# A change to a kernel

A Trainium2 kernel in raw Bass. Each change is traced through the code before it is run; then its result is given, and at the end why.

## The inputs

From the reference program:

~~~python
D_MODEL = 1024
BATCH = 1
SEQ = 256
DEPTH = 1
D_MIX = D_MODEL
D_CONV = D_MIX // 2
D_ATTN = D_MIX - D_CONV
CONV_WIDTH = 3
ATTN_HEADS = 8
HEAD_DIM = D_ATTN // ATTN_HEADS
MOBA_BLOCK = 256
MOBA_TOPK = 3
Q_CHUNK = 128
D_PROJ = 3 * D_CONV + 3 * D_ATTN
PEER_HEADS = 8
PEER_NKEYS = 128
PEER_N = PEER_NKEYS * PEER_NKEYS
PEER_DKEY = 256
PEER_TOPK = 16
PEER_CHUNK = 128
EPS = 1e-6
NEG = -1e30
kernel_name = "hymba_conv_moba_peer_block"
_drawn_inputs = setup_inputs
def setup_inputs(seed: int = 0) -> dict:
    key = jax.random.key(seed)
    ks = jax.random.split(key, 16)
    f32 = jnp.float32
    nrm = lambda k, shape, sc: jax.random.normal(k, shape, f32) * sc
    gain = lambda k, n: 1.0 + 0.02 * jax.random.normal(k, (DEPTH, n), f32)
    return {
        "x": jax.random.normal(ks[0], (BATCH, SEQ, D_MODEL), f32),
        "norm_mix_g": gain(ks[1], D_MODEL),
        "w_in": nrm(ks[2], (DEPTH, D_MODEL, D_PROJ), D_MODEL ** -0.5),
        "conv_w": nrm(ks[3], (DEPTH, CONV_WIDTH, D_CONV), CONV_WIDTH ** -0.5),
        "norm_conv_out_g": gain(ks[4], D_CONV),
        "norm_attn_out_g": gain(ks[5], D_ATTN),
        "w_out": nrm(ks[6], (DEPTH, D_MIX, D_MODEL), D_MIX ** -0.5),
        "norm_ffn_g": gain(ks[7], D_MODEL),
        "peer_w_query": nrm(ks[8], (DEPTH, D_MODEL, PEER_HEADS * PEER_DKEY), D_MODEL ** -0.5),
        "peer_sub_keys1": nrm(ks[9], (DEPTH, PEER_HEADS, PEER_NKEYS, PEER_DKEY // 2), (PEER_DKEY // 2) ** -0.5),
        "peer_sub_keys2": nrm(ks[10], (DEPTH, PEER_HEADS, PEER_NKEYS, PEER_DKEY // 2), (PEER_DKEY // 2) ** -0.5),
        "peer_down": nrm(ks[11], (DEPTH, PEER_N, D_MODEL), D_MODEL ** -0.5),
        "peer_up": nrm(ks[12], (DEPTH, PEER_N, D_MODEL), 0.5),
        "final_norm_g": 1.0 + 0.02 * jax.random.normal(ks[13], (D_MODEL,), f32),
    }
def setup_inputs(seed=0):
    import zlib
    import numpy as np
    out = dict(_drawn_inputs(seed))
    spreads = {}
    factors = {}
    for name, (base, spread) in spreads.items():
        noise = np.random.default_rng([zlib.crc32(name.encode()), seed]).standard_normal(out[name].shape)
        drawn = base * np.exp(spread * noise) if base else spread * noise
        out[name] = __import__('jax').numpy.asarray(drawn.astype(out[name].dtype))
    for name, factor in factors.items():
        out[name] = (out[name] * factor).astype(out[name].dtype)
    return out
~~~

## The kernel

This version passes the check below. Parts that the changes do not touch are left out, as marked.

~~~python
import concourse.bass as bass
from concourse import mybir
from contextlib import ExitStack
P = 128
T = 256
TT = T // P
D = 1024
KC = D // P
HEADS, HD = 8, 64
NKEYS = 128
PH, TOPK = 8, 16
EPS = 1e-6
# ... lines 13 to 57 stand in the diff
    ctx = ExitStack()
    with ctx:
        def sb(name, shape, dt=f32):
            return ctx.enter_context(nc.sbuf_tensor(name, shape, dt))
        def sem(name):
            return ctx.enter_context(nc.semaphore(name))
# ... lines 64 to 68 left out
        act_hi = sb("act_hi", [P, KC, T], f32r)
        act_lo = sb("act_lo", [P, KC, T], f32r)
# ... lines 71 to 74 left out
        ident = sb("ident", [P, P])
        iota = sb("iota", [P, P])
        cols = sb("cols", [P, 36])
        stats = sb("stats", [P, 48])
        def view(at, *shape):
            n = 1
            for s in shape:
                n *= s
            v = big[:, at:at + n]
            if len(shape) == 2:
                v = v.rearrange("p (a b) -> p a b", b=shape[1])
            if len(shape) == 3:
                v = v.rearrange("p (a b c) -> p a b c", b=shape[1], c=shape[2])
            return v
        qk_T = view(0, 8, T)
        v_sb = view(2048, TT, 512)
        mixer_T = view(3072, KC, T)
        mixed = view(5120, KC, T)
# ... lines 93 to 96 left out
        mask, ones = consts_front[:, 0:384], consts_front[:, 384:512]
        small = view(10240, 2048)
        query_T = view(12288, 16, T)
        c_gate = view(12288, 2, T)
        padded = view(12800, 2, T + 2)
# ... lines 102 to 109 stand in the diff
        square_x = view(24576, TT, D)
        x_mixed = view(28672, TT, D)
        x_sb = view(30720, TT, D)
# ... lines 113 to 127 stand in the diff
        sumsq = stats[:, 6:12].rearrange("p (a t) -> p a t", t=TT)
        neg_max = stats[:, 12:16].rearrange("p (a t) -> p a t", t=2)
        prob_sum = stats[:, 16:20].rearrange("p (a t) -> p a t", t=2)
        prob_inv = stats[:, 20:24].rearrange("p (a t) -> p a t", t=2)
        gate_sum = stats[:, 24:40]
        g_mix, g_out, g_ffn = cols[:, 0:8], cols[:, 8:16], cols[:, 16:24]
        conv_w = cols[:, 24:36].rearrange("p (c w) -> p c w", w=3)
        acc = ctx.enter_context(nc.psum_tensor("acc", [P, 4, 512], f32))
        proj = [ctx.enter_context(nc.psum_tensor(f"proj{b}", [P, 512], f32)) for b in range(2)]
        work = [ctx.enter_context(nc.psum_tensor(f"work{b}", [P, 512], f32)) for b in range(2)]
        def acc_view(k):
            return acc[:, k // 2, (k % 2) * T:(k % 2 + 1) * T]
        routed = [bank[:, :] for bank in work + proj]
        x_loaded = sem("x_loaded")
        consts_loaded = sem("consts_loaded")
        keys_loaded = sem("keys_loaded")
        gain_loaded = sem("gain_loaded")
        out_stored = sem("out_stored")
        raw_loaded = [sem(f"raw_loaded{s}") for s in range(RING)]
        hi_ready = sem("hi_ready")
        lo_by_pool = sem("lo_by_pool")
        lo_by_dve = sem("lo_by_dve")
        block_used = sem("block_used")
        proj_taken = sem("proj_taken")
        conv_taken = sem("conv_taken")
        act_step = sem("act_step")
        dve_step = sem("dve_step")
        pe_step = sem("pe_step")
        dve_ready = sem("dve_ready")
        scores_ready = sem("scores_ready")
        masked_ready = sem("masked_ready")
        exp_ready = sem("exp_ready")
        probs_ready = sem("probs_ready")
        turned_ready = sem("turned_ready")
        turned_taken = sem("turned_taken")
# ... lines 163 to 169 stand in the diff
        hot_ready = sem("hot_ready")
        hot_weighted = sem("hot_weighted")
        router_ready = sem("router_ready")
        router_act = sem("router_act")
        router_dve = sem("router_dve")
        w_ready = sem("w_ready")
        w_hi_ready = sem("w_hi_ready")
        w_lo_ready = sem("w_lo_ready")
        block = ctx.enter_context(nc.Block())
        def wait_low(eng, n):
            if split_by_pool(n):
                eng.wait_ge(lo_by_pool, pool_splits(n))
            else:
                eng.wait_ge(lo_by_dve, dve_splits(n))
        @block.sync
        def _(sp):
# ... lines 186 to 188 left out
            def refill(first, last, waits):
                with sp.Fori(0, (last - first) // RING) as r:
                    for s in range(RING):
                        semaphore, start, step = waits(s)
                        sp.wait_ge(semaphore, r * step + start)
                        load(r * RING + (first + s), s)
            def taking_turns(first):
                def waits(s):
                    n = first - RING + s
                    if s % 2 == 0:
                        return lo_by_pool, pool_splits(n), 2
                    return lo_by_dve, dve_splits(n), 2
                return waits
            for t in range(TT):
# ... lines 203 to 212 stand in the diff
            sp.wait_ge(router_ready, GROUPS)
            for s in (2, 3, 0, 1):
                load(PAIR0 + s if s >= 2 else PAIR0 + RING + s, s)
            for s in (2, 3):
                wait_low(sp, PAIR0 + s)
# ... lines 218 to 227 stand in the diff
        def _(pool):
            def split(n, s):
                pool.wait_ge(hi_ready, n + 1)
                pool.tensor_tensor(lo[:, s, :], raw[:, s, :], hi[:, s, :].bitcast(f32),
                                   ALU.subtract).then_inc(lo_by_pool, 1)
            def every_other(first, last):
                with pool.Fori(0, (last - first) // RING) as r:
                    for s in (0, 2):
                        split(r * RING + (first + s), s)
            def every(first, last):
                with pool.Fori(0, (last - first) // RING) as r:
                    for s in range(RING):
# ... lines 240 to 247 stand in the diff
                for s in range(RING):
                    pool.wait_ge(hot_ready, r * RING + (s + 1))
                    weight = picked_T[:, 2, bass.ds(r * (RING * QUAD) + s * QUAD, QUAD)]
                    pool.tensor_tensor(hot_i[:, s], hot_i[:, s],
                                       weight.unsqueeze(2).to_broadcast([P, QUAD, NKEYS]),
                                       ALU.mult).then_inc(hot_weighted, 1)
# ... lines 254 to 256 left out
        def _(act):
            def high(n, s, m=None):
                act.wait_ge(raw_loaded[s], 16 * (n // RING + 1) if m is None else m)
                act.activation(hi[:, s, :], raw[:, s, :], ACT.Copy).then_inc(hi_ready, 1)
            def highs(first, r, s):
                high(None, s, r * 16 + 16 * (first // RING + 1))
# ... lines 263 to 270 stand in the diff
            def transposed_high(gains, step):
# ... lines 272 to 285 stand in the diff
            high(2, 2)
            high(3, 3)
            act.wait_ge(consts_loaded, 64)
            transposed_high(g_mix, PE_TURNED)
            with act.Fori(0, (V0 - QK0) // RING) as r:
                for s in range(RING):
                    act.wait_ge(block_used, r * RING + (s + 1))
                    act.activation(qk_T[:, bass.ds(r * RING + s, 1), :], proj[s % 2][:, 0:T].unsqueeze(1),
                                   ACT.Copy).then_inc(proj_taken, 1)
# ... lines 295 to 300 left out
            for st in range(WOUT0 - CONV0):
# ... lines 302 to 318 left out
                if 2 <= st < HEADS + 2:
                    h = st - 2
                    act.wait_ge(turned_ready, h + 1)
                    if h >= 2:
                        act.wait_ge(head_ready, h - 1)
                    act.activation(probs_T[:, h % 2, :], acc[:, 2 + h % 2, 0:384], ACT.Copy
                                   ).then_inc(turned_taken, 1)
# ... lines 326 to 361 stand in the diff
                    act.wait_ge(block_used, r * RING + (DOWN0 + s + 1))
                    act.activation(experts[:, bass.ds(r * RING + s, 1), :], proj[s % 2][:, 0:T].unsqueeze(1),
                                   ACT.Gelu).then_inc(proj_taken, 1)
                    highs(DOWN0 + RING, r, s)
            for s in range(RING):
                i = EARLY - RING + s
                act.wait_ge(block_used, DOWN0 + i + 1)
                act.activation(experts[:, i, :], proj[s % 2][:, 0:T], ACT.Gelu).then_inc(proj_taken, 1)
                if s < 2:
                    high(PAIR0 + s, s)
            act.wait_ge(dve_ready, PICKED_SCORES)
# ... lines 373 to 391 left out
            with act.Fori(0, PAIRS // 2) as r:
                for b in range(2):
                    act.wait_ge(block_used, r * 4 + (PAIR0 + 2 * b + 1))
                    act.wait_ge(w_ready, r * 2 + (EARLY + b - 1))
                    act.activation(gelu_ring[:, b, :], proj[b][:, 0:T], ACT.Gelu).then_inc(proj_taken, 1)
                    highs(PAIR0 + RING, r, 2 * b)
                    act.wait_ge(block_used, r * 4 + (PAIR0 + 2 * b + 2))
                    weight_high(bass.ds(r * 2 + (b + 2), 1), b, r * 2 + (b + 3))
                    highs(PAIR0 + RING, r, 2 * b + 1)
            with act.Fori(0, EARLY // RING - 1) as r:
                for s in range(RING):
                    act.wait_ge(block_used, r * RING + (UP0 + s + 1))
                    weight_high(bass.ds(r * RING + (PAIRS + s + 2), 1), s % 2, r * RING + (PAIRS + s + 3))
                    highs(UP0 + RING, r, s)
            for s in range(2):
# ... lines 407 to 419 stand in the diff
            def link(done):
                chain[0] += 1
                done.then_inc(dve_step, 1)
                dve.wait_ge(dve_step, chain[0])
            def low(n, s):
                dve.wait_ge(hi_ready, n + 1)
                dve.tensor_tensor(lo[:, s, :], raw[:, s, :], hi[:, s, :].bitcast(f32),
                                  ALU.subtract).then_inc(lo_by_dve, 1)
            def scaled(source, step):
                dve.wait_ge(act_step, step)
                link(dve.reciprocal(rstd, stats[:, 2:4]))
# ... lines 431 to 442 stand in the diff
            scaled(x_sb, ACT_ROOT1)
# ... lines 444 to 451 stand in the diff
                n, c = CONV0 + st, st // 3
                if 1 <= st <= HEADS:
                    h = st - 1
                    b = h % 2
# ... lines 456 to 458 left out
                    dve.tensor_scalar(probs[:, b, P:384], probs[:, b, P:384], prob_inv[:, b, 1:2], None,
                                      ALU.mult).then_inc(probs_ready, 1)
                if st == WOUT0 - CONV0:
                    break
                if st % 3 == 1:
# ... lines 464 to 466 left out
                    done = dve.tensor_tensor(padded[:, b, 2:T + 2], proj[n % 2][:, 0:T], c_gate[:, b, :], ALU.mult)
# ... lines 468 to 489 left out
                    low(n + RING, n % RING)
            dve.wait_ge(pe_step, PE_NORMS)
            link(dve.tensor_scalar(rstd_rows[:, 0, :], work[0][:, 0:T], 1.0 / 512, EPS, ALU.mult, ALU.add))
            dve.tensor_scalar(rstd_rows[:, 1, :], work[1][:, 0:T], 1.0 / 512, EPS, ALU.mult,
# ... lines 494 to 524 stand in the diff
                done.then_inc(topk_step, 1)
                return taken[0]
            def top16(values, left, best, at, rows):
                first = [step(dve.max(best[:, h, 0:8], values[:, h, :])) for h in range(rows)]
                for h in range(rows):
                    dve.wait_ge(topk_step, first[h])
                    step(dve.max_index(at[:, h, 0:8], best[:, h, 0:8], values[:, h, :]))
                rest = []
                for h in range(rows):
                    rest.append(step(dve.match_replace(left[:, h, :], best[:, h, 0:8], values[:, h, :], LOWEST)))
                second = []
                for h in range(rows):
                    dve.wait_ge(topk_step, rest[h])
                    second.append(step(dve.max(best[:, h, 8:16], left[:, h, :])))
                for h in range(rows):
# ... lines 540 to 550 stand in the diff
                    halves[:, :, 1, :].unsqueeze(2).to_broadcast([P, PH, TOPK, TOPK]), ALU.add))
                best = picked[:, 2, t, :].rearrange("p (h k) -> p h k", k=TOPK)
                top16(pairs, pairs_left, best, pos.rearrange("p (h k) -> p h k", k=TOPK), PH)
                dve.tensor_scalar(pos_ab[:, 0, :], pos, 4, None, ALU.logical_shift_right)
# ... lines 555 to 610 left out
            with dve.Fori(0, PAIRS // 2) as r:
                for b in range(2):
                    dve.wait_ge(proj_taken, r * 2 + (28 + EARLY + b + 1))
                    row = experts[:, bass.ds(r * 2 + (EARLY + b), 1), :]
                    dve.tensor_tensor(row, row, gelu_ring[:, b, :].unsqueeze(1), ALU.mult).then_inc(w_ready, 1)
                    weight_low(bass.ds(r * 2 + (b + 2), 1), b, r * 2 + (b + 3))
                    low(r * RING + (PAIR0 + RING + 2 * b + 1), 2 * b + 1)
            with dve.Fori(0, EARLY // RING - 1) as r:
                for s in range(RING):
                    weight_low(bass.ds(r * RING + (PAIRS + s + 2), 1), s % 2, r * RING + (PAIRS + s + 3))
                    low(r * RING + (UP0 + RING + s), s)
# ... lines 622 to 646 stand in the diff
                            for half in range(width):
                                done = pe.matmul(target(t, half), left[:, part], right(r, half),
                                                 start=start and left is left_hi and r is hi,
                                                 stop=stop and left is left_lo)
                return done
            def transposes(step, seen):
                pe.wait_ge(dve_step, seen)
                for k in range(KC):
                    for t in range(TT):
                        done = pe.transpose(acc_view(k)[:, t * P:(t + 1) * P],
                                            x_scaled[:, t, k * P:(k + 1) * P], ident[:, :])
# ... lines 658 to 669 stand in the diff
                for c in range(2):
                    k = 2 * (n - V0) + c
                    done = token_product(act_hi[:, k, :], act_lo[:, k, :],
                                         lambda r, half: r[:, s, c * 512:(c + 1) * 512],
                                         lambda t, half: acc[:, t, :], 1, k == 0, k == KC - 1)
                done.then_inc(block_used, 1)
            for st in range(WOUT0 - CONV0):
# ... lines 677 to 687 left out
                if st < HEADS:
                    if st >= 2:
                        pe.wait_ge(masked_ready, st - 1)
                    rows = slice(HD * (st % 2), HD * (st % 2) + HD)
# ... lines 692 to 695 left out
                if 2 <= st < HEADS + 2:
# ... lines 697 to 700 left out
                    for b in range(3):
                        done = pe.transpose(acc[:, 2 + h % 2, b * P:(b + 1) * P],
                                            probs[:, h % 2, b * P:(b + 1) * P], ident[:, :])
                    done.then_inc(turned_ready, 1)
                if 3 <= st < HEADS + 3:
                    h = st - 3
                    pe.wait_ge(turned_taken, h + 1)
                    if h == 0:
                        pe.wait_ge(act_step, ACT_V)
                    if h >= 4 and h % 2 == 0:
                        pe.wait_ge(heads_taken, h // 2 - 1)
                    rows = slice(HD * (h % 2), HD * (h % 2) + HD)
                    target = acc[rows, (h // 2) % 2, :]
                    vh = v_sb[:, :, h * HD:(h + 1) * HD]
                    pe.matmul(target[:, 0:P], vh[:, 0, :], probs_T[:, h % 2, 0:P], start=True, stop=True)
# ... lines 716 to 766 stand in the diff
                    done = pe.transpose(work[c // 2][:, at * P:(at + 1) * P], picked[:, c, t, :], ident[:, :])
            done.then_inc(pe_step, 1)
            def router(s):
                for u in range(QUAD):
                    done = pe.matmul(routed[s][:, u * NKEYS:(u + 1) * NKEYS], hot_j[:, s, u, :], hot_i[:, s, u, :],
                                     start=True, stop=True)
                done.then_inc(router_ready, 1)
            for g in range(RING):
                pe.wait_ge(hot_weighted, g + 1)
                if g < 2:
                    pe.wait_ge(act_step, ACT_PICKED)
                else:
                    pe.wait_ge(proj_taken, 28 + EARLY)
                router(g)
            with pe.Fori(0, GROUPS // RING - 1) as r:
                for s in range(RING):
# ... lines 783 to 792 stand in the diff
                    pe.wait_ge(lo_by_pool, r * 2 + pool_splits(PAIR0 + 2 * b))
                    pe.wait_ge(proj_taken, r * 2 + (28 + EARLY + b - 1))
# ... lines 795 to 814 stand in the diff
def kernel(x, norm_mix_g, w_in, conv_w, norm_conv_out_g, norm_attn_out_g, w_out, norm_ffn_g, peer_w_query,
           peer_sub_keys1, peer_sub_keys2, peer_down, peer_up, final_norm_g):
    import numpy as np
    import concourse.bacc as bacc
    from concourse.bass_utils import run_bass_kernel_spmd
    w_in, w_out, wq = np.asarray(w_in)[0], np.asarray(w_out)[0], np.asarray(peer_w_query)[0]
    down, up = np.asarray(peer_down)[0], np.asarray(peer_up)[0]
    b_cols, c_cols, h_cols = (columns_of(w_in, 512 * g, 4) for g in range(3))
    down = down.reshape(NKEYS, NKEYS, KC, P).transpose(0, 3, 2, 1).reshape(NKEYS, P, D)
    up = up.reshape(NKEYS, NKEYS, D)
# ... lines 825 to 835 left out
    keys = np.stack([np.asarray(peer_sub_keys1)[0], np.asarray(peer_sub_keys2)[0]], axis=1)
    keys = np.ascontiguousarray(keys.transpose(3, 0, 1, 2).reshape(P, 2 * PH * NKEYS))
# ... lines 838 to 858 left out
~~~

## The check

Each version is built for the chip and then run in the instruction-level simulator with its race detector on. The run must end, and the outputs must be finite and agree with the reference within bounds. A version can fail by a data race, a semaphore race, a deadlock, NaN or inf, wrong values, a read of memory that it has not written, or a refusal by the build. The simulator fills memory that was never written with NaN and refuses most reads of bytes that still belong to an earlier tile.

## Change 1, to the kernel above

~~~diff
--- before.py
+++ after.py
@@ -13,45 +13,30 @@
 NEG = -1e30
 LOWEST = -3.4e38
 QK0, V0, CONV0, WOUT0, WQ0, DOWN0 = 0, 8, 12, 24, 32, 48
-EARLY = 40
+EARLY = 28
 PAIR0 = DOWN0 + EARLY
 PAIRS = NKEYS - EARLY
 UP0 = PAIR0 + 2 * PAIRS
 BLOCKS = UP0 + EARLY
 RING = 4
+POOL0 = WQ0 + RING
 MIXED_LO = UP0 + RING
 QUAD = 4
 GROUPS = T // QUAD
-(ACT_SUMSQ1, ACT_ROOT1, ACT_X_HI, ACT_V, ACT_ROOT2, ACT_MIXED_HI, ACT_SUMSQ3, ACT_ROOT3, ACT_X2_HI, ACT_EXP,
- ACT_PICKED, ACT_SUMSQ4, ACT_SUMSQ4_B, ACT_ROOT4) = range(1, 15)
-(MS_X, MS_MIXER, X_MIXED, MS_X_MIXED, PICKED_SCORES, MS_FINAL, RESULT) = range(1, 8)
+(ACT_SUMSQ1, ACT_ROOT1, ACT_V, ACT_ROOT2, ACT_SUMSQ3, ACT_ROOT3, ACT_EXP, ACT_PICKED) = range(1, 9)
+(MS_X, MS_MIXER, X_MIXED, X_MIXED_B, MS_X_MIXED, PICKED_SCORES) = range(1, 7)
+SPLIT_X, SPLIT_MIXER, SPLIT_X_MIXED = 0, 4, 12
 PE_TURNED, PE_NORMS, PE_TURNED2, PE_PICKED = range(1, 5)
-DVE_SCALED, DVE_X_LO, DVE_MIXED_LO, DVE_SCALED2, DVE_X2_LO, DVE_PICKED = 2, 3, 34, 36, 37, 64
-def pool_splits(n):
-    if n < CONV0:
-        return n // 2 + 1
-    if n < WOUT0:
-        return CONV0 // 2 + (n - CONV0) + 1
-    base = CONV0 // 2 + WOUT0 - CONV0
-    if n < DOWN0:
-        return base + (n - WOUT0) // 2 + 1
-    base += (DOWN0 - WOUT0) // 2
-    if n < PAIR0:
-        return base + (n - DOWN0) + 1
-    return base + EARLY + (n - PAIR0) // 2 + 1
-def dve_splits(n):
-    if n < CONV0:
-        return n // 2 + 1
-    if n < DOWN0:
-        return CONV0 // 2 + (n - WOUT0) // 2 + 1
-    base = CONV0 // 2 + (DOWN0 - WOUT0) // 2
-    if n < MIXED_LO:
-        return base + (n - PAIR0) // 2 + 1
-    return base + (MIXED_LO - PAIR0) // 2 + (n - MIXED_LO) + 1
+DVE_SCALED, DVE_SCALED2, DVE_PICKED = 2, 34, 61
 def split_by_pool(n):
-    if CONV0 <= n < WOUT0 or DOWN0 <= n < PAIR0:
+    if CONV0 <= n < WOUT0 or POOL0 <= n < PAIR0:
         return True
     return n < MIXED_LO and n % 2 == 0
+POOL_SPLITS = [sum(split_by_pool(m) for m in range(n + 1)) for n in range(BLOCKS)]
+def pool_splits(n):
+    return POOL_SPLITS[n]
+def dve_splits(n):
+    return n + 1 - POOL_SPLITS[n]
 def block_kernel(nc, x, stream, keys, columns, consts, final_g, out):
     f32, f32r, u32 = mybir.dt.float32, mybir.dt.float32r, mybir.dt.uint32
     ALU, ACT, AX = mybir.AluOpType, mybir.ActivationFunctionType, mybir.AxisListType
@@ -102,8 +87,10 @@
         taps = view(13400, 2, 3, T)
         keys_sb = view(16384, 16, NKEYS)
         scores = view(18432, TT, 16, NKEYS)
-        scores_left = view(22528, 16, NKEYS)
-        first_index = view(22528, 16, TOPK)
+        scores_left = view(22528, 4, NKEYS)
+        first_index = view(23040, 16, TOPK)
+        pos_ab = view(23296, 2, P).bitcast(u32)
+        ranks = view(23552, 2, P)
         pairs = view(24576, PH, TOPK * TOPK)
         pairs_left = view(26624, PH, TOPK * TOPK)
         x_scaled = view(26624, TT, D)
@@ -113,15 +100,13 @@
         lookup = view(30720, PH * TOPK, TOPK)
         mixer_sq = view(18432, KC, T)
         rstd_rows = view(20480, 2, T)
-        top1 = small[:, 0:256].rearrange("p (h k) -> p h k", k=TOPK)
-        top1_at = small[:, 256:512].bitcast(u32).rearrange("p (h k) -> p h k", k=TOPK)
-        pos = small[:, 512:640].bitcast(u32)
-        pos_ab = small[:, 640:896].bitcast(u32).rearrange("p (a k) -> p a k", a=2)
-        ranks = small[:, 896:1152].rearrange("p (a k) -> p a k", a=2)
+        top1 = small[:, 0:512].rearrange("p (t h k) -> p t h k", t=TT, k=TOPK)
+        top1_at = small[:, 512:1024].bitcast(u32).rearrange("p (t h k) -> p t h k", t=TT, k=TOPK)
+        pos = small[:, 1024:1152].bitcast(u32)
         picked = small[:, 1152:1920].rearrange("p (c t k) -> p c t k", c=3, t=TT)
         final_gain = view(0, D)
         result = view(D, TT, D)
-        final_sq = view(3 * D, D)
+        final_sq = [view(3 * D, D), view(4 * D, D)]
         hot_i = raw[:, 0:2, :].rearrange("p a (b u n) -> p (a b) u n", b=2, u=QUAD)
         hot_j = raw[:, 2:4, :].rearrange("p a (b u n) -> p (a b) u n", b=2, u=QUAD)
         ms, root, rstd = stats[:, 0:2], stats[:, 2:4], stats[:, 4:6]
@@ -163,7 +148,15 @@
         head_ready = sem("head_ready")
         heads_taken = sem("heads_taken")
         c_taken = sem("c_taken")
+        conv_squared = sem("conv_squared")
         mixed_ready = sem("mixed_ready")
+        act_high = sem("act_high")
+        act_split = sem("act_split")
+        total_ready = sem("total_ready")
+        final_sum = sem("final_sum")
+        final_ms = sem("final_ms")
+        final_root = sem("final_root")
+        result_ready = sem("result_ready")
         key_scores = sem("key_scores")
         key_scores_taken = sem("key_scores_taken")
         topk_step = sem("topk_step")
@@ -203,10 +196,11 @@
                 sp.dma_start(x_sb[:, t, :], x[t * P:(t + 1) * P, :]).then_inc(x_loaded, 16)
             for s in range(RING):
                 load(s, s)
+            sp.dma_start(keys_sb, keys.rearrange("p (h n) -> p h n", n=NKEYS)).then_inc(keys_loaded, 16)
             refill(RING, CONV0 + RING, taking_turns(RING))
             refill(CONV0 + RING, WOUT0 + RING, lambda s: (lo_by_pool, pool_splits(CONV0 + s), RING))
-            refill(WOUT0 + RING, DOWN0 + RING, taking_turns(WOUT0 + RING))
-            refill(DOWN0 + RING, PAIR0, lambda s: (lo_by_pool, pool_splits(DOWN0 + s), RING))
+            refill(WOUT0 + RING, POOL0 + RING, taking_turns(WOUT0 + RING))
+            refill(POOL0 + RING, PAIR0, lambda s: (lo_by_pool, pool_splits(POOL0 + s), RING))
             for s in range(2):
                 wait_low(sp, PAIR0 - RING + s)
                 load(PAIR0 + s, s)
@@ -218,10 +212,10 @@
                 load(PAIR0 + RING + s, s)
             refill(PAIR0 + 2 * RING, MIXED_LO + RING, taking_turns(PAIR0 + 2 * RING))
             refill(MIXED_LO + RING, BLOCKS, lambda s: (lo_by_dve, dve_splits(MIXED_LO + s), RING))
-            sp.wait_ge(w_lo_ready, 16)
+            sp.wait_ge(w_lo_ready, 20)
             sp.dma_start(final_gain, final_g.partition_broadcast(P)).then_inc(gain_loaded, 16)
             for t in range(TT):
-                sp.wait_ge(dve_ready, RESULT + t)
+                sp.wait_ge(result_ready, t + 1)
                 sp.dma_start(out[t * P:(t + 1) * P, :], result[:, t, :]).then_inc(out_stored, 16)
             sp.wait_ge(out_stored, 16 * TT)
         @block.gpsimd
@@ -240,8 +234,8 @@
                         split(r * RING + (first + s), s)
             every_other(QK0, CONV0)
             every(CONV0, WOUT0)
-            every_other(WOUT0, DOWN0)
-            every(DOWN0, PAIR0)
+            every_other(WOUT0, POOL0)
+            every(POOL0, PAIR0)
             split(PAIR0, 0)
             pool.wait_ge(act_step, ACT_PICKED)
             with pool.Fori(0, GROUPS // RING) as r:
@@ -263,8 +257,9 @@
             def root(ready, out_ap, in_ap):
                 act.wait_ge(dve_ready, ready)
                 act.activation(out_ap, in_ap, ACT.Sqrt).then_inc(act_step, 1)
-            def sum_of_squares(source, which):
+            def sum_of_squares(source, which, semaphore, first, step):
                 for t in range(TT):
+                    act.wait_ge(semaphore, first + step * t)
                     done = act.activation(square_x[:, t, :], source[:, t, :], ACT.Square,
                                           accum_out=sumsq[:, which, t:t + 1])
                 done.then_inc(act_step, 1)
@@ -272,14 +267,13 @@
                 act.wait_ge(pe_step, step)
                 for k in range(KC):
                     done = act.activation(act_hi[:, k, :], acc_view(k), ACT.Copy, scale=gains[:, k:k + 1])
-                done.then_inc(act_step, 1)
+                    if k % 2:
+                        done.then_inc(act_high, 1)
             act.dma_start(cols[:, :], columns).then_inc(consts_loaded, 16)
             act.dma_start(ident[:, :], consts[:, 0:128]).then_inc(consts_loaded, 16)
             act.dma_start(iota[:, :], consts[:, 128:256]).then_inc(consts_loaded, 16)
             act.dma_start(consts_front, consts[:, 256:768]).then_inc(consts_loaded, 16)
-            act.dma_start(keys_sb, keys.rearrange("p (h n) -> p h n", n=NKEYS)).then_inc(keys_loaded, 16)
-            act.wait_ge(x_loaded, 16 * TT)
-            sum_of_squares(x_sb, 0)
+            sum_of_squares(x_sb, 0, x_loaded, 16, 16)
             high(0, 0)
             high(1, 1)
             root(MS_X, stats[:, 2:4], ms)
@@ -326,36 +320,37 @@
                 if 3 <= st < HEADS + 3 and st % 2 == 0:
                     h = st - 3
                     act.wait_ge(head_ready, h + 1)
-                    act.activation(mixer_T[:, 4 + h // 2, :], acc[:, (h // 2) % 2, 0:T], ACT.Copy
+                    act.activation(mixer_T[:, 4 + h // 2, :], acc[:, (h // 2) % 2, 0:T], ACT.Copy)
+                    act.activation(mixer_sq[:, 4 + h // 2, :], acc[:, (h // 2) % 2, 0:T], ACT.Square
                                    ).then_inc(heads_taken, 1)
-            act.wait_ge(heads_taken, HEADS // 2)
-            act.activation(mixer_sq[:, 4:8, :], mixer_T[:, 4:8, :], ACT.Square).then_inc(heads_taken, 1)
-            act.wait_ge(conv_taken, 8)
-            act.activation(mixer_sq[:, 0:4, :], mixer_T[:, 0:4, :], ACT.Square).then_inc(heads_taken, 1)
+            act.preload_act_table(ACT.Sqrt)
+            for c in range(4):
+                act.wait_ge(conv_taken, 2 * c + 2)
+                act.activation(mixer_sq[:, c, :], mixer_T[:, c, :], ACT.Square).then_inc(conv_squared, 1)
             root(MS_MIXER, rstd_rows, rstd_rows)
             for c in range(KC):
                 act.wait_ge(mixed_ready, c + 1)
-                done = act.activation(act_hi[:, c, :], mixed[:, c, :], ACT.Copy)
-            done.then_inc(act_step, 1)
+                act.activation(act_hi[:, c, :], mixed[:, c, :], ACT.Copy).then_inc(act_high, 1)
             with act.Fori(0, (WQ0 - WOUT0) // RING) as r:
                 for s in range(RING):
                     act.wait_ge(block_used, r * RING + (WOUT0 + s + 1))
                     highs(WOUT0 + RING, r, s)
-            act.wait_ge(dve_ready, X_MIXED)
-            sum_of_squares(x_mixed, 1)
+            sum_of_squares(x_mixed, 1, dve_ready, X_MIXED, 1)
             root(MS_X_MIXED, stats[:, 2:4], ms)
             transposed_high(g_ffn, PE_TURNED2)
-            with act.Fori(0, (DOWN0 - WQ0) // RING) as r:
-                for s in range(RING):
-                    act.wait_ge(block_used, r * RING + (WQ0 + s + 1))
-                    act.activation(query_T[:, bass.ds(r * RING + s, 1), :], proj[s % 2][:, 0:T].unsqueeze(1),
-                                   ACT.Copy).then_inc(proj_taken, 1)
-                    highs(WQ0 + RING, r, s)
-            for q in range(8):
-                act.wait_ge(key_scores, q + 1)
-                act.activation(scores[:, q // 4, 4 * (q % 4):4 * (q % 4) + 4, :],
-                               work[q % 2][:, :].rearrange("p (h n) -> p h n", n=NKEYS),
-                               ACT.Copy).then_inc(key_scores_taken, 1)
+            def key_scores_out(q):
+                for t in range(TT):
+                    act.wait_ge(key_scores, TT * q + t + 1)
+                    act.activation(scores[:, t, 4 * q:4 * q + 4, :],
+                                   work[t][:, :].rearrange("p (h n) -> p h n", n=NKEYS),
+                                   ACT.Copy).then_inc(key_scores_taken, 1)
+            for k in range(DOWN0 - WQ0):
+                act.wait_ge(block_used, WQ0 + k + 1)
+                act.activation(query_T[:, k, :], proj[k % 2][:, 0:T], ACT.Copy).then_inc(proj_taken, 1)
+                high(WQ0 + k + RING, k % RING)
+                if k >= 6 and k % 4 == 2:
+                    key_scores_out((k - 6) // 4)
+            key_scores_out(3)
             act.preload_act_table(ACT.Gelu)
             with act.Fori(0, EARLY // RING - 1) as r:
                 for s in range(RING):
@@ -407,13 +402,14 @@
                 m = NKEYS - 2 + s
                 act.wait_ge(block_used, BLOCKS - RING + s + 1)
                 weight_high(slice(m, m + 1), s, m + 1)
-            act.wait_ge(block_used, BLOCKS)
+            act.preload_act_table(ACT.Sqrt)
             for t in range(TT):
-                if t:
-                    act.wait_ge(act_step, ACT_SUMSQ4 + t - 1)
-                act.activation(final_sq, acc[:, 2 * t:2 * t + 2, :].rearrange("p a n -> p (a n)"),
-                               ACT.Square, accum_out=sumsq[:, 2, t:t + 1]).then_inc(act_step, 1)
-            root(MS_FINAL, stats[:, 2:4], ms)
+                act.wait_ge(total_ready, t + 1)
+                act.activation(final_sq[t], acc[:, 2 * t:2 * t + 2, :].rearrange("p a n -> p (a n)"),
+                               ACT.Square, accum_out=sumsq[:, 2, t:t + 1]).then_inc(final_sum, 1)
+            for t in range(TT):
+                act.wait_ge(final_ms, t + 1)
+                act.activation(stats[:, 2 + t:3 + t], ms[:, t:t + 1], ACT.Sqrt).then_inc(final_root, 1)
         @block.vector
         def _(dve):
             chain = [0]
@@ -431,12 +427,13 @@
                 for t in range(TT):
                     done = dve.tensor_scalar(x_scaled[:, t, :], source[:, t, :], rstd[:, t:t + 1], None, ALU.mult)
                 link(done)
-            def transposed_low(gains, step):
-                dve.wait_ge(act_step, step)
+            def transposed_low(gains, first):
                 for k in range(KC):
+                    dve.wait_ge(act_high, first + k // 2 + 1)
                     done = dve.scalar_tensor_tensor(act_lo[:, k, :], acc_view(k), gains[:, k:k + 1],
                                                     act_hi[:, k, :].bitcast(f32), ALU.mult, ALU.subtract)
-                link(done)
+                    if k % 2:
+                        done.then_inc(act_split, 1)
             dve.wait_ge(act_step, ACT_SUMSQ1)
             dve.tensor_scalar(ms, sumsq[:, 0, :], 1.0 / D, EPS, ALU.mult, ALU.add).then_inc(dve_ready, 1)
             low(1, 1)
@@ -444,8 +441,7 @@
             assert chain[0] == DVE_SCALED, chain[0]
             low(3, 3)
             dve.memset(padded[:, :, 0:2], 0.0)
-            transposed_low(g_mix, ACT_X_HI)
-            assert chain[0] == DVE_X_LO, chain[0]
+            transposed_low(g_mix, SPLIT_X)
             for n in range(5, CONV0, 2):
                 low(n, n % RING)
             for st in range(WOUT0 - CONV0 + 1):
@@ -494,31 +490,26 @@
                               ALU.add).then_inc(dve_ready, 1)
             dve.wait_ge(act_step, ACT_ROOT2)
             link(dve.reciprocal(rstd_rows, rstd_rows))
-            for c in range(KC):
-                dve.scalar_tensor_tensor(mixed[:, c, :], mixer_T[:, c, :], g_out[:, c:c + 1],
-                                         rstd_rows[:, c // 4, :], ALU.mult, ALU.mult).then_inc(mixed_ready, 1)
-            dve.wait_ge(act_step, ACT_MIXED_HI)
-            for c in range(KC):
-                done = dve.tensor_tensor(act_lo[:, c, :], mixed[:, c, :], act_hi[:, c, :].bitcast(f32), ALU.subtract)
-            link(done)
-            assert chain[0] == DVE_MIXED_LO, chain[0]
+            for c in range(KC + 2):
+                if c < KC:
+                    dve.scalar_tensor_tensor(mixed[:, c, :], mixer_T[:, c, :], g_out[:, c:c + 1],
+                                             rstd_rows[:, c // 4, :], ALU.mult, ALU.mult).then_inc(mixed_ready, 1)
+                if c >= 2:
+                    dve.wait_ge(act_high, SPLIT_MIXER + c - 1)
+                    dve.tensor_tensor(act_lo[:, c - 2, :], mixed[:, c - 2, :], act_hi[:, c - 2, :].bitcast(f32),
+                                      ALU.subtract).then_inc(act_split, 1)
             for n in range(WOUT0 + RING + 1, WQ0 + RING, 2):
                 low(n, n % RING)
             dve.wait_ge(block_used, WQ0)
             for t in range(TT):
-                done = dve.tensor_tensor(x_mixed[:, t, :].rearrange("p (a n) -> p a n", a=2),
-                                         acc[:, 2 * t:2 * t + 2, :],
-                                         x_sb[:, t, :].rearrange("p (a n) -> p a n", a=2), ALU.add)
-            done.then_inc(dve_ready, 1)
+                dve.tensor_tensor(x_mixed[:, t, :].rearrange("p (a n) -> p a n", a=2),
+                                  acc[:, 2 * t:2 * t + 2, :],
+                                  x_sb[:, t, :].rearrange("p (a n) -> p a n", a=2), ALU.add).then_inc(dve_ready, 1)
             dve.wait_ge(act_step, ACT_SUMSQ3)
             dve.tensor_scalar(ms, sumsq[:, 1, :], 1.0 / D, EPS, ALU.mult, ALU.add).then_inc(dve_ready, 1)
             scaled(x_mixed, ACT_ROOT3)
             assert chain[0] == DVE_SCALED2, chain[0]
-            transposed_low(g_ffn, ACT_X2_HI)
-            assert chain[0] == DVE_X2_LO, chain[0]
-            with dve.Fori(0, (DOWN0 - WQ0) // RING - 1) as r:
-                for s in (1, 3):
-                    low(r * RING + (WQ0 + RING + s), s)
+            transposed_low(g_ffn, SPLIT_X_MIXED)
             taken = [0]
             def step(done):
                 taken[0] += 1
@@ -540,11 +531,14 @@
                     dve.wait_ge(topk_step, second[h])
                     last = step(dve.max_index(at[:, h, 8:16], best[:, h, 8:16], left[:, h, :]))
                 dve.wait_ge(topk_step, last)
+            for q in range(4):
+                for t in range(TT):
+                    rows = slice(4 * q, 4 * q + 4)
+                    dve.wait_ge(key_scores_taken, TT * q + t + 1)
+                    top16(scores[:, t, rows, :], scores_left, top1[:, t, rows, :], top1_at[:, t, rows, :], 4)
             for t in range(TT):
-                dve.wait_ge(key_scores_taken, 4 * (t + 1))
-                top16(scores[:, t], scores_left, top1, top1_at, 16)
-                link(dve.tensor_copy(first_index, top1_at))
-                halves = top1.rearrange("p (h a) k -> p h a k", a=2)
+                link(dve.tensor_copy(first_index, top1_at[:, t]))
+                halves = top1[:, t].rearrange("p (h a) k -> p h a k", a=2)
                 link(dve.tensor_tensor(
                     pairs.rearrange("p h (a b) -> p h a b", b=TOPK),
                     halves[:, :, 0, :].unsqueeze(3).to_broadcast([P, PH, TOPK, TOPK]),
@@ -622,25 +616,29 @@
             for s in range(2):
                 m = NKEYS - 2 + s
                 weight_low(slice(m, m + 1), s, m + 1)
-            dve.wait_ge(act_step, ACT_SUMSQ4 + 1)
-            dve.tensor_scalar(ms, sumsq[:, 2, :], 1.0 / D, EPS, ALU.mult, ALU.add).then_inc(dve_ready, 1)
-            dve.wait_ge(act_step, ACT_ROOT4)
-            link(dve.reciprocal(rstd, stats[:, 2:4]))
             dve.wait_ge(gain_loaded, 16)
             for t in range(TT):
+                dve.wait_ge(final_sum, t + 1)
+                dve.tensor_scalar(ms[:, t:t + 1], sumsq[:, 2, t:t + 1], 1.0 / D, EPS, ALU.mult,
+                                  ALU.add).then_inc(final_ms, 1)
+            for t in range(TT):
+                dve.wait_ge(final_root, t + 1)
+                link(dve.reciprocal(rstd[:, t:t + 1], stats[:, 2 + t:3 + t]))
                 dve.scalar_tensor_tensor(result[:, t, :], acc[:, 2 * t:2 * t + 2, :].rearrange("p a n -> p (a n)"),
-                                         rstd[:, t:t + 1], final_gain, ALU.mult, ALU.mult).then_inc(dve_ready, 1)
+                                         rstd[:, t:t + 1], final_gain, ALU.mult, ALU.mult).then_inc(result_ready, 1)
         @block.tensor
         def _(pe):
-            def rows_product(s, target, first=True, last=True):
+            def rows_product(s, target, split=None):
                 for k in range(KC):
+                    if split is not None and k % 2 == 0:
+                        pe.wait_ge(act_split, split + k // 2 + 1)
                     part = slice(k * P, (k + 1) * P)
                     pe.matmul(target, hi[:, s, part], act_hi[:, k, :], start=(k == 0), stop=False)
                     pe.matmul(target, hi[:, s, part], act_lo[:, k, :], start=False, stop=False)
                     done = pe.matmul(target, lo[:, s, part], act_hi[:, k, :], start=False, stop=(k == KC - 1))
                 return done
-            def token_product(left_hi, left_lo, right, target, width, start, stop):
-                for t in range(TT):
+            def token_product(left_hi, left_lo, right, target, width, start, stop, tiles=range(TT)):
+                for t in tiles:
                     part = slice(t * P, (t + 1) * P)
                     for left, rights in ((left_hi, (hi, lo)), (left_lo, (hi,))):
                         for r in rights:
@@ -658,12 +656,11 @@
                 done.then_inc(pe_step, 1)
             pe.wait_ge(consts_loaded, 64)
             transposes(PE_TURNED, DVE_SCALED)
-            pe.wait_ge(dve_step, DVE_X_LO)
             for n in range(QK0, V0):
                 wait_low(pe, n)
                 if n >= 2:
                     pe.wait_ge(proj_taken, n - 1)
-                rows_product(n % RING, proj[n % 2][:, 0:T]).then_inc(block_used, 1)
+                rows_product(n % RING, proj[n % 2][:, 0:T], SPLIT_X if n == 0 else None).then_inc(block_used, 1)
             for n in range(V0, CONV0):
                 wait_low(pe, n)
                 s = n % RING
@@ -716,51 +713,55 @@
                     pe.matmul(target[:, P:T], vh[:, 0, :], probs_T[:, h % 2, P:2 * P], start=True, stop=False)
                     pe.matmul(target[:, P:T], vh[:, 1, :], probs_T[:, h % 2, 2 * P:384], start=False,
                               stop=True).then_inc(head_ready, 1)
-            for half, ready in ((1, HEADS // 2 + 1), (0, HEADS // 2 + 2)):
-                pe.wait_ge(heads_taken, ready)
+            for half in (1, 0):
                 for c in range(4):
+                    if half:
+                        pe.wait_ge(heads_taken, c + 1)
+                    else:
+                        pe.wait_ge(conv_squared, c + 1)
                     done = pe.matmul(work[half][:, 0:T], ones, mixer_sq[:, 4 * half + c, :],
                                      start=(c == 0), stop=(c == 3))
             done.then_inc(pe_step, 1)
-            pe.wait_ge(dve_step, DVE_MIXED_LO)
             for n in range(WOUT0, WQ0):
                 wait_low(pe, n)
                 s, c = n % RING, n - WOUT0
+                pe.wait_ge(act_split, SPLIT_MIXER + c + 1)
                 token_product(act_hi[:, c, :], act_lo[:, c, :],
                               lambda r, half: r[:, s, half * 512:(half + 1) * 512],
                               lambda t, half: acc[:, 2 * t + half, :], 2, c == 0, c == KC - 1
                               ).then_inc(block_used, 1)
             transposes(PE_TURNED2, DVE_SCALED2)
-            pe.wait_ge(dve_step, DVE_X2_LO)
-            for t in range(TT):
-                for half in range(2):
-                    pe.matmul(acc[:, 2 * t + half, :], ident[:, :], x_mixed[:, t, half * 512:(half + 1) * 512],
-                              start=True, stop=False)
-            with pe.Fori(0, (DOWN0 - WQ0) // RING) as r:
-                for s in range(RING):
-                    by_pool = s % 2 == 0
-                    pe.wait_ge(lo_by_pool if by_pool else lo_by_dve,
-                               r * 2 + (pool_splits if by_pool else dve_splits)(WQ0 + s))
-                    pe.wait_ge(proj_taken, r * RING + (12 + s - 1))
-                    rows_product(s, proj[s % 2][:, 0:T]).then_inc(block_used, 1)
+            def key_products(q):
+                pe.wait_ge(proj_taken, 12 + 4 * q + 4)
+                for t in range(TT):
+                    if q:
+                        pe.wait_ge(key_scores_taken, TT * (q - 1) + t + 1)
+                    for h in range(4):
+                        row = 4 * q + h
+                        done = pe.matmul(work[t][:, h * NKEYS:(h + 1) * NKEYS],
+                                         query_T[:, row, t * P:(t + 1) * P], keys_sb[:, row, :],
+                                         start=True, stop=True)
+                    done.then_inc(key_scores, 1)
             pe.wait_ge(keys_loaded, 16)
-            pe.wait_ge(proj_taken, 28)
-            for q in range(8):
-                if q >= 2:
-                    pe.wait_ge(key_scores_taken, q - 1)
-                for h in range(4):
-                    row = 4 * (q % 4) + h
-                    done = pe.matmul(work[q % 2][:, h * NKEYS:(h + 1) * NKEYS],
-                                     query_T[:, row, (q // 4) * P:(q // 4 + 1) * P], keys_sb[:, row, :],
-                                     start=True, stop=True)
-                done.then_inc(key_scores, 1)
+            for k in range(DOWN0 - WQ0):
+                wait_low(pe, WQ0 + k)
+                pe.wait_ge(proj_taken, 12 + k - 1)
+                rows_product(k % RING, proj[k % 2][:, 0:T], SPLIT_X_MIXED if k == 0 else None
+                             ).then_inc(block_used, 1)
+                if k == 0:
+                    for t in range(TT):
+                        for half in range(2):
+                            pe.matmul(acc[:, 2 * t + half, :], ident[:, :],
+                                      x_mixed[:, t, half * 512:(half + 1) * 512], start=True, stop=False)
+                if k >= 5 and k % 4 == 1:
+                    key_products((k - 5) // 4)
+            key_products(3)
             with pe.Fori(0, EARLY // RING) as r:
                 for s in range(RING):
                     pe.wait_ge(lo_by_pool, r * RING + pool_splits(DOWN0 + s))
                     pe.wait_ge(proj_taken, r * RING + (28 + s - 1))
                     rows_product(s, proj[s % 2][:, 0:T]).then_inc(block_used, 1)
             pe.wait_ge(dve_step, DVE_PICKED)
-            pe.wait_ge(key_scores_taken, 8)
             for c in range(3):
                 for t in range(TT):
                     at = (2 * c + t) % 4
@@ -783,10 +784,10 @@
                     pe.wait_ge(hot_weighted, r * RING + (RING + s + 1))
                     pe.wait_ge(router_dve, r * RING + (s + 1))
                     router(s)
-            def up(s, b, stop):
+            def up(s, b, stop=False, tiles=range(TT)):
                 return token_product(w_hi[:, b, :], w_lo[:, b, :],
                                      lambda r, half: r[:, s, half * 512:(half + 1) * 512],
-                                     lambda t, half: acc[:, 2 * t + half, :], 2, False, stop)
+                                     lambda t, half: acc[:, 2 * t + half, :], 2, False, stop, tiles)
             pe.wait_ge(w_ready, EARLY)
             with pe.Fori(0, PAIRS // 2) as r:
                 for b in range(2):
@@ -795,20 +796,24 @@
                     rows_product(2 * b, proj[b][:, 0:T]).then_inc(block_used, 1)
                     pe.wait_ge(lo_by_dve, r * 2 + dve_splits(PAIR0 + 2 * b + 1))
                     pe.wait_ge(w_lo_ready, r * 2 + (b + 1))
-                    up(2 * b + 1, b, False).then_inc(block_used, 1)
+                    up(2 * b + 1, b).then_inc(block_used, 1)
             for s in range(RING):
                 wait_low(pe, UP0 + s)
                 pe.wait_ge(w_lo_ready, PAIRS + s + 1)
-                up(s, s % 2, False).then_inc(block_used, 1)
+                up(s, s % 2).then_inc(block_used, 1)
             with pe.Fori(0, EARLY // RING - 2) as r:
                 for s in range(RING):
                     pe.wait_ge(lo_by_dve, r * RING + dve_splits(MIXED_LO + s))
                     pe.wait_ge(w_lo_ready, r * RING + (PAIRS + RING + s + 1))
-                    up(s, s % 2, False).then_inc(block_used, 1)
+                    up(s, s % 2).then_inc(block_used, 1)
             for s in range(RING):
                 wait_low(pe, BLOCKS - RING + s)
                 pe.wait_ge(w_lo_ready, NKEYS - RING + s + 1)
-                up(s, s % 2, s == RING - 1).then_inc(block_used, 1)
+                if s < RING - 1:
+                    up(s, s % 2).then_inc(block_used, 1)
+                else:
+                    for t in range(TT):
+                        up(s, s % 2, True, [t]).then_inc(total_ready, 1)
 def columns_of(w, first, count):
     part = w[:, first:first + count * P].reshape(KC, P, count, P)
     return part.transpose(2, 1, 0, 3).reshape(count, P, D)
~~~

### Trace

1. Diff in order.
 - Constants: EARLY 28 (PAIR0 76, PAIRS 100, UP0 276, MIXED_LO 280, BLOCKS 304), POOL0 36, renumbered act_step and dve_ready targets, table-based split counts.
 - Views: scores_left cut to 4 rows; first_index, pos_ab and ranks moved; top1 and top1_at hold both t; final_sq has two buffers.
 - New semaphores: conv_squared, act_high, act_split, total_ready, final_sum, final_ms, final_root, result_ready.
 - SP: keys load moved here, refill ranges, w_lo_ready 20, result_ready. Pool: the ranges change at POOL0.
 - ACT: sum_of_squares waits per t, act_high increments, head squares in the loop, query projection interleaved with key scores, split final.
 - DVE: transposed_low in pairs, mixed loop, per-quarter top16, split final.
 - PE: act_split waits, key_products, last `up` per t.

2. Split counts. Blocks 32 and 34 go to Pool, 33 and 35 to DVE, 36 to 75 to Pool. DVE runs `range(WOUT0 + RING + 1, WQ0 + RING, 2)` = 29, 31, 33, 35, so its removed Fori is not missed. SP `refill(28, 40, ...)` waits on blocks 24 to 35 alternately; `refill(40, 76, ...)` waits on Pool from block 36. The lengths 12 and 36 divide by 4. These agree.

3. Chain constants. One link each went with act_lo of x, of the mixer and of x_mixed. Old 36 becomes 34 (two removed) and old 64 becomes 61 (three removed), matching DVE_SCALED2 and DVE_PICKED. act_step now gives 1, 2, V 3, root2 4, sumsq3 5, root3 6, EXP 7, PICKED 8. dve_ready: 1, 2, then 3 and 4 for x_mixed, 5 for ms, 6 for picked scores. Consistent.

4. Does transposed_low read an acc bank while ACT reads it? `acc_view(k)` lies in bank k // 2. ACT increments act_high only at odd k, after both halves. DVE for k=0 waits for 1, and by then ACT is in bank 1; k=7 waits for 4. The banks stay apart. The PE seed matmuls into acc come after `rows_product(..., SPLIT_X_MIXED)`, whose k=6 wait is act_split 16, the last DVE read of acc. Closed.

5. Mixed loop. Trip c=2 waits act_high 5, meaning act_hi[0]; ACT produced it after mixed_ready 1, so DVE's read of its own mixed[:, 0] is ordered. Trip c=9 waits 12 and splits chunk 7. PE at c=7 waits act_split 12. Good.

6. Views. scores ends at 22528, scores_left at 23040, first_index at 23296, pos_ab at 23552, ranks at 23808, pairs starts at 24576. In small: top1 0:512, top1_at 512:1024, pos 1024:1152, picked from 1152. No overlap. Uses of these in the left-out lines 555 to 610 cannot be checked.

7. Key scores. Trip k=5: PE waits proj_taken 16, which ACT reaches at k=3. ACT at k=6 waits block_used 39, which PE gives after key_products(0), then key_scores 1 and 2. Trip k=13, q=2: PE needs proj_taken 24 and key_scores_taken 3 and 4, given at ACT's k=10. q=3 needs 28 and takes 5 and 6, given at k=14. No cycle. Each work[t] bank is rewritten only after its taken count, so PE and ACT do not meet there.

8. sum_of_squares for x. SP issues `sp.dma_start(x_sb[:, t, :], ...).then_inc(x_loaded, 16)` for t=0 and t=1 back to back, with no wait between them. The old text had `act.wait_ge(x_loaded, 16 * TT)`, that is 32, the full total. The call `sum_of_squares(x_sb, 0, x_loaded, 16, 16)` now waits `first + step * t`: 16 at t=0, 32 at t=1. Is 16 proof that tile 0 landed?

9. Each transfer covers 128 partitions, so k=16 and each of 16 SDMA engines posts +1 when its share lands. Both are in flight on one semaphore. Engines 0 to 7 may finish both tiles, giving 16, while engines 8 to 15 have finished neither. "DMA: Bandwidth & Descriptors" of the Trainium skill describes precisely this: with two DMAs in flight on one semaphore, the second one's early engine completions fill the first one's count, and completion is not FIFO per issuing engine. ACT would then square x_sb[:, 0, :] in partitions that have not landed.

10. Does any other line order it? The ACT instructions before that wait are four dma_starts of columns and constants, which order nothing about x. SP puts nothing between the two loads. The t=1 wait of 32 comes after the t=0 activation was issued. So nothing closes it. For contrast, consts_loaded is waited for at 64, the total of four DMAs, raw_loaded has one semaphore per slot, and keys_loaded has one DMA.

11. The remaining new waits. The act_high, final_sum, final_ms and final_root semaphores each have one compute engine as incrementer. `total_ready` 1 follows the t=0 products; ACT reads banks 0 and 1 while PE writes 2 and 3. DVE reads acc after final_root 1, which ACT issues after both squares. final_sq[1] covers big 4096 to 5119, written after all products of t=1; ACT's write of final_sq[0] precedes that but uses 3072 to 4095, whose expert rows 12 to 15 have long been weighted. The gain load to 0:1024 waits for w_lo_ready 20. No wait on block_used 304 remains in the printed lines.

12. Norm products. PE waits heads_taken c + 1 for chunks 4 + c, each count given by the Square of that chunk. conv_squared does the same for the convolution chunks; its source wait `2 * c + 2` rests on conv_taken increments partly in left-out lines, while the old total of 8 fits two per chunk.

13. Weighing. The counts, banks and views close. One fault stands: the wait for 16 on x_loaded can be met by a mix of increments from two unordered DMAs. It exists in every schedule as a structure, at the first compute instruction of the kernel. The forecast is a semaphore race report on x_loaded. The missing data order on x_sb is its consequence and could be reported as a data race instead, less likely.

Verdict before the run: it fails with a semaphore race (chance of passing: 9 in 100).

### Result

The version failed with a semaphore race.

~~~text
SemaphoreRace: Activation (I-541) waits for semaphore $100 x_loaded >= 16, which can be met by SP (I-52) (incremented it to 16) and also by SP (I-53) (incremented it to 32): on hardware the wait may pass after either.
~~~

## Trying a fix

Steps 8 to 10 already found this: I-52 and I-53 are the SP loads of x_sb tiles 0 and 1, and I-541 is the Activation wait for 16 at t=0. A repair can use a count to which only tile 0 contributes; one semaphore per tile supplies it without delaying either load.

~~~diff
--- before.py
+++ after.py
@@ -124,5 +124,5 @@
             return acc[:, k // 2, (k % 2) * T:(k % 2 + 1) * T]
         routed = [bank[:, :] for bank in work + proj]
-        x_loaded = sem("x_loaded")
+        x_loaded = [sem(f"x_loaded{t}") for t in range(TT)]
         consts_loaded = sem("consts_loaded")
         keys_loaded = sem("keys_loaded")
@@ -194,5 +194,5 @@
                 return waits
             for t in range(TT):
-                sp.dma_start(x_sb[:, t, :], x[t * P:(t + 1) * P, :]).then_inc(x_loaded, 16)
+                sp.dma_start(x_sb[:, t, :], x[t * P:(t + 1) * P, :]).then_inc(x_loaded[t], 16)
             for s in range(RING):
                 load(s, s)
@@ -260,5 +260,5 @@
             def sum_of_squares(source, which, semaphore, first, step):
                 for t in range(TT):
-                    act.wait_ge(semaphore, first + step * t)
+                    act.wait_ge(semaphore[t], first + step * t)
                     done = act.activation(square_x[:, t, :], source[:, t, :], ACT.Square,
                                           accum_out=sumsq[:, which, t:t + 1])
@@ -274,5 +274,5 @@
             act.dma_start(iota[:, :], consts[:, 128:256]).then_inc(consts_loaded, 16)
             act.dma_start(consts_front, consts[:, 256:768]).then_inc(consts_loaded, 16)
-            sum_of_squares(x_sb, 0, x_loaded, 16, 16)
+            sum_of_squares(x_sb, 0, x_loaded, 16, 0)
             high(0, 0)
             high(1, 1)
@@ -336,5 +336,5 @@
                     act.wait_ge(block_used, r * RING + (WOUT0 + s + 1))
                     highs(WOUT0 + RING, r, s)
-            sum_of_squares(x_mixed, 1, dve_ready, X_MIXED, 1)
+            sum_of_squares(x_mixed, 1, [dve_ready] * TT, X_MIXED, 1)
             root(MS_X_MIXED, stats[:, 2:4], ms)
             transposed_high(g_ffn, PE_TURNED2)
~~~

Each x_loaded semaphore now receives one increment of 16 from one DMA, so a wait for 16 proves that its tile has landed. The x_mixed call still waits for dve_ready 3 and 4. ACT_SUMSQ1 follows both tile waits, which keeps the DVE reads ordered. One more semaphore is a small cost. The remaining risks are a left-out use of x_loaded and a fault in the reused views or left-out lines that this early race report hid. Chance of passing: 83 in 100.

The patched version passed the check.

The run confirms that a semaphore per tile removes the race, and no second fault appeared; the patched version was not run on a chip. The patch cures the fault: the wait at t=0 can be met by tile 0's load alone. It keeps both loads in flight and the per-tile squares, adds no order beyond what each Square needs, and costs one more semaphore. The list form of the `dve_ready` call keeps its counts.

## Why change 1 failed

A count on a semaphore that several DMAs in flight increment names none of them until it reaches their total. The rule is in the message and in the Trainium skill's "DMA: Bandwidth & Descriptors". Before the change `act.wait_ge(x_loaded, 16 * TT)` waited for that total, so it held whichever load ended first.

A chip could be harmed too: by that page the Square for t = 0 could read partitions of `x_sb[:, 0, :]` that have not landed and give a wrong sum. Not run on a chip.

The trace in hindsight. The forecast of a semaphore race was right, and steps 8 to 10 decided it; they hold. Recounted: 8 + 8 engine completions give 16 with neither tile complete; DVE_SCALED2 36 − 2 = 34; DVE_PICKED 64 − 3 = 61; refill lengths 12 and 36. Step 6 left the uses of the moved views in left-out lines open, and step 12 left the `conv_taken` increments open; the patched version keeps both unchanged and passes, which settles them for the simulator. Step 13's doubt, semaphore race or data race on `x_sb`, is settled by the message.

To carry over. When a wait for the total of several DMAs on one semaphore is split into waits for partial counts, check whether those DMAs can be in flight together; if they can, a partial count names none of them.
